# A change to a kernel

A Trainium2 kernel in Tile. Each change is traced through the code before it is run; then its result is given, and at the end why.

## The inputs

From the reference program:

~~~python
D_MODEL = 1024
BATCH = 1
SEQ = 512
DEPTH = 1
N_META = 16
BLOCK_Q = 128
RMS_EPS = 1e-6
MLA_HEADS = 16
MLA_Q_RANK = 256
MLA_KV_RANK = 128
MLA_NOPE_DIM = 64
MLA_ROPE_DIM = 32
MLA_V_DIM = 64
MLA_WIDTH = MLA_HEADS * MLA_V_DIM
MLA_SCALE = 1.0 / math.sqrt(MLA_NOPE_DIM + MLA_ROPE_DIM)
ROPE_THETA = 10000.0
FOX_HEADS = 16
FOX_HEAD_DIM = 64
FOX_WIDTH = FOX_HEADS * FOX_HEAD_DIM
FOX_SCALE = 1.0 / math.sqrt(FOX_HEAD_DIM)
IN_SPLITS = (MLA_Q_RANK, MLA_KV_RANK, MLA_ROPE_DIM, MLA_WIDTH,
             FOX_WIDTH, FOX_WIDTH, FOX_WIDTH, FOX_HEADS, FOX_WIDTH,
             D_MODEL, D_MODEL)
IN_WIDTH = sum(IN_SPLITS)
kernel_name = 'hybrid_mla_fox_gated_merge'
_drawn_inputs = setup_inputs
def setup_inputs(seed: int = 0) -> dict:
    key = jax.random.key(seed)
    ks = jax.random.split(key, 13)
    f32 = jnp.float32
    def gain(k, n):
        return 1.0 + 0.1 * jax.random.normal(k, (DEPTH, n), f32)
    def dense(k, fan_in, fan_out):
        return jax.random.normal(k, (DEPTH, fan_in, fan_out), f32) * fan_in ** -0.5
    return {
        'x': jax.random.normal(ks[0], (BATCH, SEQ, D_MODEL), f32),
        'meta_tokens': jax.random.normal(ks[1], (N_META, D_MODEL), f32),
        'pre_norm_g': gain(ks[2], D_MODEL),
        'w_in': dense(ks[3], D_MODEL, IN_WIDTH),
        'fox_forget_b': jax.random.uniform(ks[4], (DEPTH, FOX_HEADS), f32, 1.0, 4.0),
        'mla_q_norm_g': gain(ks[5], MLA_Q_RANK),
        'mla_kv_norm_g': gain(ks[6], MLA_KV_RANK),
        'w_uq': dense(ks[7], MLA_Q_RANK, MLA_HEADS * (MLA_NOPE_DIM + MLA_ROPE_DIM)),
        'w_ukv': dense(ks[8], MLA_KV_RANK, MLA_HEADS * (MLA_NOPE_DIM + MLA_V_DIM)),
        'w_br_mla': dense(ks[9], MLA_WIDTH, D_MODEL),
        'w_br_fox': dense(ks[10], FOX_WIDTH, D_MODEL),
        'w_out': dense(ks[11], D_MODEL, D_MODEL),
        'post_norm_g': gain(ks[12], D_MODEL),
    }
def setup_inputs(seed=0):
    import zlib
    import numpy as np
    out = dict(_drawn_inputs(seed))
    spreads = {}
    factors = {}
    for name, (base, spread) in spreads.items():
        noise = np.random.default_rng([zlib.crc32(name.encode()), seed]).standard_normal(out[name].shape)
        drawn = base * np.exp(spread * noise) if base else spread * noise
        out[name] = __import__('jax').numpy.asarray(drawn.astype(out[name].dtype))
    for name, factor in factors.items():
        out[name] = (out[name] * factor).astype(out[name].dtype)
    return out
~~~

## The kernel

This version passes the check below. Parts that the changes do not touch are left out, as marked.

~~~python
import math
from contextlib import ExitStack, nullcontext
import numpy as np
import concourse.bass as bass
import concourse.tile as tile
from concourse import mybir
from concourse.masks import make_identity
from concourse._compat import with_exitstack
F32 = mybir.dt.float32
F32R = mybir.dt.float32r
F16 = mybir.dt.float16
BF16 = mybir.dt.bfloat16
I32 = mybir.dt.int32
AF = mybir.ActivationFunctionType
ALU = mybir.AluOpType
AX = mybir.AxisListType
PSUM = bass.MemoryType.PSUM
DRAM = bass.MemoryType.DRAM
D = 1024
S = 512
META = 16
L = S + META
NH = 16
KD = D // 128
EPS = 1e-6
R_Q = 256
R_KV = 128
NOPE = 64
ROPE = 32
HD = 64
THETA = 10000.0
O_CQ, O_ZM, O_FQ, O_FK, O_FV, O_F, O_ZF, O_GA, O_GB = 0, 416, 1440, 2464, 3488, 4512, 4528, 5552, 6576
NSM = R_Q + R_KV + ROPE + NH
SC_MLA = 1.0 / math.sqrt(NOPE + ROPE)
SC_FOX = 1.0 / math.sqrt(HD)
NEG = -1.0e30
PSCALE = 512.0
GRP = ((0, 1, 2), (3,))
SF_STEP = 272
PN_STEP = 5
HALF = 272
ROW = 64
def f32(ap):
    return ap.bitcast(F32)
@with_exitstack
def block_kernel(ctx: ExitStack, tc: tile.TileContext, x, meta_tokens, pre_norm_g, w_in, fox_forget_b,
# ... lines 47 to 56 left out
    const = ctx.enter_context(tc.tile_pool(name="const", bufs=1))
    dram = ctx.enter_context(tc.tile_pool(name="dram", bufs=1, space=DRAM))
    ident = const.tile([128, 128], F32, tag="ident", name="ident")
    make_identity(nc, ident)
    eps_t = const.tile([128, 32], F32, tag="eps", name="eps_t")
    nc.gpsimd.memset(eps_t[:, 0:1], EPS)
    nc.gpsimd.memset(eps_t[:, 1:2], 4.0 * EPS)
    uT0 = [const.tile([128, KD, ROW + L - META], F32R, tag=n, name=n) for n in ("uTh", "uTl")]
    uTh, uTl = (t[:, :, ROW - META :] for t in uT0)
    padp = ctx.enter_context(tc.tile_pool(name="padp", bufs=1, side="right"))
    pad = padp.tile([128, 56], F32, tag="pad", name="pad")
    c_dram = dram.tile([NH, L], F32, tag="cdram", name="c_dram")
    qpe_dram = dram.tile([NH, 2, 2, 16, S], F32, tag="qpedram", name="qpe_dram")
    wp = ctx.enter_context(tc.tile_pool(name="wp", bufs=3))
    uid = [0]
    written, sums_out = [False], []
    behind, lead, exps, halved, lowered = [], [], [], {}, {}
    def dma(out, src, start=None):
        with tc.issue_after(sums_out[0]) if written[0] and sums_out else nullcontext():
            ins = (start or nc.sync.dma_start)(out=out, in_=src)
        if written[0]:
            tc.keep_in_program_order(ins)
        return ins.ins
    def mm(*a, **k):
        nc.tensor.matmul(*a, **k)
    def tps(*a):
        nc.tensor.transpose(*a)
    def split_lo(eng, lo, src, hi):
        return eng.tensor_tensor(out=lo, in0=src, in1=f32(hi), op=ALU.subtract)
    def wload(srcs):
        uid[0] += 1
        u = uid[0]
        raw = wp.tile([128, 1024], F32, tag="wraw", name=f"wraw{u}")
# ... lines 90 to 100 left out
        return u, raw, parts, n
    low = [nc.gpsimd]
    def wsplit(ld):
        u, raw, parts, n = ld
        wh, wl = (wp.tile([128, 1024], F32R, tag=t, name=f"{t}{u}") for t in ("wh", "wl"))
        with tc.issue_after(behind[0]) if behind else nullcontext():
            nc.scalar.copy(wh[:, :n], raw[:, :n])
        split_lo(low[0], wl[:, :n], raw[:, :n], wh[:, :n])
        return [(wh[:, o : o + w], wl[:, o : o + w]) for o, w in parts]
    def wunit(srcs):
        return wsplit(wload(srcs))
    def weights(srcs, wrap):
        st = {}
        def load():
            if "l" not in st:
                st["l"] = wload(srcs())
        def get():
            load()
            return wrap(wsplit(st["l"]))
        get.load = load
        return get
    def by_k(part, nk):
        h, l = (t.rearrange("p (k f) -> p k f", k=nk) for t in part)
        return (lambda k: h[:, k, :]), (lambda k: l[:, k, :])
    def passes(ps, wh, wl, ah, al, nk, sl):
        n = 0
        for k in range(nk):
            for w, a in ((wh, ah), (wh, al), (wl, ah)):
                mm(ps, w(k), a(k)[:, sl], start=(n == 0), stop=(n == 3 * nk - 1))
                n += 1
    thp = ctx.enter_context(tc.tile_pool(name="thp", bufs=5, side="right"))
    cctx = ExitStack()
    cqk = cctx.enter_context(tc.tile_pool(name="cqk", bufs=1))
    cTh = cqk.tile([128, 3, L], F32R, tag="cTh", name="cTh")
    cTl = cqk.tile([128, 3, L], F32R, tag="cTl", name="cTl")
    accp = ctx.enter_context(tc.tile_pool(name="accp", bufs=3, space=PSUM))
    def acc(name):
        return accp.tile([128, 512], F32, tag="acc", name=name)
    ths = {}
    def unit(name, getw, act, nk, sls, done):
        st = {}
        out = []
        def prep():
            if "w" not in st:
                st["w"] = getw()
            return True
        for i, sl in enumerate(sls):
            n = sl.stop - sl.start
            for k in range(nk):
                def fn(i=i, sl=sl, k=k, n=n):
                    if "b" not in st:
                        st["b"] = prep()
                        for load in getattr(out[0][1], "nxt", ()):
                            load()
                    if k == 0:
                        st["ps"] = acc(f"{name}{i}")
                    ps = st["ps"][:, :n]
                    (wh, wl), (ah, al) = st["w"], act(k)
                    for q, (w, a) in enumerate(((wh, ah), (wh, al), (wl, ah))):
                        mm(ps, w(k), a[:, sl], start=(k == 0 and q == 0), stop=(k == nk - 1 and q == 2))
                    if k == nk - 1:
                        done(i, ps)
# ... lines 163 to 167 left out
    REAL = [slice(META, L)]
    ALLT = [slice(0, HALF), slice(HALF, L)]
    def u_act(k):
        return uTh[:, k, :], uTl[:, k, :]
    def cq_act(k):
        return cTh[:, k, :], cTl[:, k, :]
    def ckv_act(k):
        return cTh[:, 2, :], cTl[:, 2, :]
    def win_w(off, i):
        return weights(lambda: [win[:, :, off + 128 * i : off + 128 * i + 128]], lambda w: by_k(w[0], KD))
    def run(steps):
        for _, fn in steps:
            fn()
    fctx = ExitStack()
    hlp = fctx.enter_context(tc.tile_pool(name="hlp", bufs=2))
    fx = fctx.enter_context(tc.tile_pool(name="fx", bufs=1))
    CT = fx.tile([128, L], F32R, tag="CT", name="CT")
    ONE = fx.tile([128, 128], F32R, tag="ONE", name="ONE")
    KP = [fx.tile([128, L], F32R, tag=n, name=n) for n in ("KPH", "KPL")]
    nc.vector.memset(f32(CT), 0.0)
    nc.vector.memset(f32(ONE), 0.0)
    for h in range(2):
        nc.vector.memset(f32(ONE[64 * h : 64 * h + 2, :]), 1.0)
    nc.gpsimd.memset(f32(KP[1]), 0.0)
    hls = {}
    def hl_done(key, n, w):
        def done(i, ps):
            if i == 0:
                hls[key] = hlp.tile([128, 2, n], F32R, tag=f"hl{key[0]}", name="hl" + "".join(map(str, key)))
            hl = hls[key]
            o = w * i
            w_ = min(w, n - o)
            with tc.high_priority(offset=30):
                halved[key, i] = nc.scalar.copy(hl[:, 0, o : o + w_], ps).ins
                lowered[key, i] = split_lo(nc.vector, hl[:, 1, o : o + w_], ps, hl[:, 0, o : o + w_]).ins
        return done
    def q_fox(pr):
        return unit(f"fq{pr}", win_w(O_FQ, pr), u_act, KD, REAL, hl_done(("q", 1, pr), S, S))
    def k_fox(pr):
        return unit(f"fk{pr}", win_w(O_FK, pr), u_act, KD, ALLT, hl_done(("k", 1, pr), L, HALF))
    lctx = ExitStack()
    with ExitStack() as ph:
        pa = ph.enter_context(tc.tile_pool(name="pa", bufs=2))
        pa1 = ph.enter_context(tc.tile_pool(name="pa1", bufs=1))
        pal = lctx.enter_context(tc.tile_pool(name="pal", bufs=1, side="right"))
        ppt = ph.enter_context(tc.tile_pool(name="ppt", bufs=2, space=PSUM))
        pps = ph.enter_context(tc.tile_pool(name="pps", bufs=2, space=PSUM, side="right"))
        warm = pa1.tile([1, 16], F32, tag="warm", name="warm")
# ... lines 216 to 218 left out
        def load_h(t):
            pool, tag = (wp, "wraw") if t < 3 else (pa, "ht")
            hts[t] = pool.tile([128, D], F32, tag=tag, name=f"ht{t}")
            if t == 0:
                for sl in halves:
                    nc.sync.dma_start(hts[t][:, sl], x2[0:128, sl])
            elif t < 4:
                nc.sync.dma_start(hts[t], x2[128 * t : 128 * t + 128])
            else:
                nc.sync.dma_start(hts[t][0:META], meta_tokens)
        load_h(0)
        g8 = pa1.tile([KD, 128], F32, tag="g8", name="g8")
        nc.sync.dma_start(g8, pre_norm_g[0].rearrange("(k p) -> k p", p=128))
        gcol = pa1.tile([128, KD], F32, tag="gcol", name="gcol")
        load_h(1)
        wsh = pa1.tile([128, KD, NSM], F32R, tag="wsh", name="wsh")
        wsl = pa1.tile([128, KD, NSM], F32R, tag="wsl", name="wsl")
        wsr = []
        nsm0 = NSM - NH
        for c in range(4):
            r = pa.tile([128, 2, NSM], F32, tag="wsr", name=f"wsr{c}", bufs=4)
            nc.sync.dma_start(r[:, :, 0:nsm0], win[:, 2 * c : 2 * c + 2, 0:nsm0])
            nc.sync.dma_start(r[:, :, nsm0:], win[:, 2 * c : 2 * c + 2, O_F : O_F + NH])
            wsr.append(r)
        def small_hi(c, copy):
            return copy(wsh[:, 2 * c : 2 * c + 2, :], wsr[c])
        def small_lo(c, eng):
            cs = slice(2 * c, 2 * c + 2)
            return eng.tensor_tensor(out=wsl[:, cs, :], in0=wsr[c], in1=f32(wsh[:, cs, :]), op=ALU.subtract)
        for t in (2, 4, 3):
            load_h(t)
        gq = pa1.tile([128, R_Q + R_KV], F32, tag="gq", name="gq")
        nc.sync.dma_start(gq[:, 0:R_Q], mla_q_norm_g[0:1].broadcast_to([128, R_Q]))
        nc.sync.dma_start(gq[:, R_Q:], mla_kv_norm_g[0:1].broadcast_to([128, R_KV]))
        rt = pa1.tile([128, 5, 4, 16], F32, tag="rt", name="rt")
        nc.sync.dma_start(rt, rope_tok)
        fb = pa1.tile([NH, 1], F32, tag="fb", name="fb")
        nc.sync.dma_start(fb, fox_forget_b.rearrange("a h -> h a"))
        fa = pal.tile([NH, 3, L], F32, tag="fa", name="fa")
        nc.gpsimd.memset(fa[:, 2], 0.0)
        fT = pal.tile([NH, L], F32, tag="fT", name="fT")
        def rstd(dst, ss, n, epsc, rows, pin=lambda ins: ins):
            pin(nc.scalar.activation(dst, ss, AF.Sqrt, bias=eps_t[:rows, epsc : epsc + 1], scale=1.0 / n))
            pin(nc.vector.reciprocal(dst, dst))
        hns, sts, pts0, squared = {}, {}, {}, {}
        def squares(t, pin):
            rows = 128 if t < 4 else META
            ht = hts[t]
            hn = hns[t] = pa.tile([128, D], F32, tag="hn", name=f"hn{t}", bufs=3)
            st1 = sts[t] = pa.tile([128, 16], F32, tag="st1", name=f"st1_{t}")
            if t == 0:
                for i, sl in enumerate(halves):
                    pin(nc.scalar.activation(hn[:, sl], ht[:, sl], AF.Square, accum_out=st1[:, 2 + i : 3 + i]))
                pin(nc.vector.tensor_scalar(out=st1[:, 0:1], in0=st1[:, 2:3], scalar1=1.0 / D, scalar2=EPS, op0=ALU.mult,
                                            op1=ALU.add))
                pin(nc.scalar.activation(st1[:, 1:2], st1[:, 3:4], AF.Sqrt, bias=st1[:, 0:1], scale=1.0 / D))
                pin(nc.vector.reciprocal(st1[:, 1:2], st1[:, 1:2]))
            else:
                pin(nc.scalar.activation(hn[:rows], ht[:rows], AF.Square, accum_out=st1[:rows, 0:1]))
                rstd(st1[:rows, 1:2], st1[:rows, 0:1], D, 0, rows, pin)
        def scaled(t, pin):
            rows = 128 if t < 4 else META
            for sl in halves if t == 0 else [slice(0, D)]:
                pin(nc.vector.tensor_scalar(out=hns[t][:rows, sl], in0=hts[t][:rows, sl], scalar1=sts[t][:rows, 1:2],
                                            scalar2=None, op0=ALU.mult))
        def turn(t):
            rows = 128 if t < 4 else META
            for half in range(2):
                pt = acc(f"pt{t}_{half}").rearrange("p (a b) -> p a b", a=4) if t in (1, 4) else \
                    ppt.tile([128, 4, 128], F32, tag="pt", name=f"pt{t}_{half}")
                pts0[t, half] = pt
                for kk in range(4):
                    k = 4 * half + kk
                    tps(pt[:, kk, :rows], hns[t][:rows, 128 * k : 128 * k + 128], ident[:rows, :rows])
        def turned(t, lo, ks, pin):
            rows, d0 = (128, META + 128 * t) if t < 4 else (META, 0)
            for k in ks:
                src = pts0[t, k // 4][:, k % 4, :rows]
                hi, gk = uTh[:, k, d0 : d0 + rows], gcol[:, k : k + 1]
                if lo:
                    pin(nc.vector.scalar_tensor_tensor(out=uTl[:, k, d0 : d0 + rows], in0=src, scalar=gk, in1=f32(hi),
                                                       op0=ALU.mult, op1=ALU.subtract))
                else:
                    pin(nc.scalar.activation(hi, src, AF.Copy, scale=gk))
        def turned_all(t):
            rows, d0 = (128, META + 128 * t) if t < 4 else (META, 0)
            for half in range(2):
                um = pa.tile([128, 4, 16], F32, tag="um", name=f"um{t}_{half}")
                ks, ts = slice(4 * half, 4 * half + 4), slice(d0, d0 + rows)
                nc.vector.tensor_tensor(out=um, in0=pts0[t, half][:, :, :rows], op=ALU.mult,
                                        in1=gcol[:, ks].unsqueeze(2).broadcast_to([128, 4, rows]))
                nc.scalar.copy(uTh[:, ks, ts], um)
                split_lo(nc.vector, uTl[:, ks, ts], um, uTh[:, ks, ts])
        psms = {}
        def small(t, which, ks=range(KD)):
            d0, q0 = (META + 128 * t, 0) if t < 4 else (0, R_Q)
            if t not in psms:
                psms[t] = acc("psm4")[:, 0:NSM] if t == 4 else pps.tile([128, NSM], F32, tag="psm", name=f"psm{t}")
            ts = slice(d0, d0 + 128)
            for k in ks:
                for q, (u, w) in enumerate(((uTh, wsh), (uTl, wsh), (uTh, wsl))):
                    if q in which:
                        mm(psms[t][:, q0:], u[:, k, ts], w[:, k, q0:], start=(k == 0 and q == 0),
                           stop=(k == KD - 1 and q == 2))
        def back(t):
            rows, d0, q0 = (128, META + 128 * t, 0) if t < 4 else (META, 0, R_Q)
            psm = psms[t]
            sm = pa.tile([128, NSM], F32, tag="sm", name=f"sm{t}")
            st2 = pa.tile([128, 16], F32, tag="st2", name=f"st2_{t}")
            k0 = R_Q + R_KV
            both = [(a, b, i) for a, b, i in ((0, R_Q, 0), (R_Q, k0, 1)) if a >= q0]
            for a, b, i in both:
                squared[t] = nc.scalar.activation(sm[:rows, a:b], psm[:rows, a:b], AF.Square, scale=(b - a) ** -0.5,
                                                  accum_out=st2[:rows, i : i + 1]).ins
            tm = pa.tile([128, 2, 2, 16], F32, tag="tm", name=f"tm{t}")
            for i in range(2):
                for cs in range(2):
                    nc.vector.tensor_tensor(out=tm[:rows, i, cs], in0=psm[:rows, k0 + 16 * i : k0 + 16 * i + 16],
                                            in1=rt[:rows, t, 2 * i + cs], op=ALU.mult)
            nc.vector.tensor_tensor(out=sm[:rows, k0 : k0 + 32].rearrange("p (a b) -> p a b", a=2), in0=tm[:rows, 0],
                                    in1=tm[:rows, 1], op=ALU.add)
            rstd(st2[:rows, 2 + both[0][2] : 4], st2[:rows, both[0][2] : 2], 1, 0, rows)
            nc.scalar.copy(sm[:rows, k0 + 32 :], psm[:rows, k0 + 32 :])
            for a, b, i in both:
                nc.vector.scalar_tensor_tensor(out=sm[:rows, a:b], in0=psm[:rows, a:b], scalar=st2[:rows, 2 + i : 3 + i],
                                               in1=gq[:rows, a:b], op0=ALU.mult, op1=ALU.mult)
            return sm
        def latent(t, sm):
            rows, d0, q0 = (128, META + 128 * t, 0) if t < 4 else (META, 0, R_Q)
            k0 = R_Q + R_KV
            pc = pps.tile([128, 4, 128], F32, tag="pc", name=f"pc{t}", bufs=1)
            i0 = q0 // 128
            for i in range(i0, 3):
                tps(pc[:, i, :rows], sm[:rows, 128 * i : 128 * i + 128], ident[:rows, :rows])
            tps(pc[0 : ROPE + NH, 3, :rows], sm[:rows, k0:NSM], ident[:rows, :rows])
            ds = slice(d0, d0 + rows)
            with tc.high_priority(offset=60):
                nc.scalar.copy(cTh[:, i0:3, ds], pc[:, i0:3, :rows])
                nc.scalar.copy(KP[0][0:ROPE, ds], pc[0:ROPE, 3, :rows])
                nc.scalar.activation(fT[:, ds], pc[ROPE : ROPE + NH, 3, :rows], AF.Identity, bias=fb)
                split_lo(nc.vector, cTl[:, i0:3, ds], pc[:, i0:3, :rows], cTh[:, i0:3, ds])
                split_lo(nc.vector, KP[1][0:ROPE, ds], pc[0:ROPE, 3, :rows], KP[0][0:ROPE, ds])
        order = tc.manual_schedule(engines={mybir.EngineType.PE})
        ph.enter_context(order)
        pin = tc.keep_in_program_order
        free = lambda ins: ins
        spun = acc("spun")
        for _ in range(10):
            mm(spun, ONE, CT[:, 0:512], start=True, stop=True)
        gps = ppt.tile([128, 4, 128], F32, tag="pt", name="gps")
        tps(gps[:, 0, 0:KD], g8, ident[0:KD, 0:KD])
        squares(0, pin)
        scaled(0, pin)
        pin(nc.vector.tensor_copy(gcol, gps[:, 0, 0:KD]))
        turn(0)
        for _ in range(4):
            mm(spun, ONE, CT[:, 0:512], start=True, stop=True)
        squares(1, pin)
        scaled(1, pin)
        for c in range(3):
            pin(small_hi(c, nc.gpsimd.tensor_copy))
        turned(0, 0, range(KD), pin)
        small(0, (0,), range(2))
        turn(1)
        turned(0, 1, range(KD), pin)
        pin(small_lo(0, nc.gpsimd))
        turned(1, 0, range(KD), pin)
        turned(1, 1, range(KD), pin)
        pin(small_hi(3, nc.scalar.copy))
        small(0, (1,), range(2))
        small(0, (0, 1), range(2, 6))
        small(1, (0, 1), range(6))
        small(0, (0, 1), range(6, KD))
        small(1, (0, 1), range(6, KD))
        for c in (1, 2, 3):
            pin(small_lo(c, nc.vector))
        squares(2, pin)
        scaled(2, pin)
        squares(4, pin)
        scaled(4, pin)
        squares(3, pin)
        scaled(3, pin)
        small(0, (2,))
        sms = {0: back(0)}
        turn(2)
        turn(4)
        small(1, (2,))
        turned_all(4)
        turned(2, 0, range(KD), free)
        turned(2, 1, range(KD), free)
        sms[1] = back(1)
        three, first_half, second_half = (0, 1, 2), range(KD // 2), range(KD // 2, KD)
        small(4, three)
        sms[4] = back(4)
        latent(0, sms[0])
        turn(3)
        turned(3, 0, range(KD), free)
        turned(3, 1, range(KD), free)
        small(2, three, first_half)
        latent(1, sms[1])
        small(2, three, second_half)
        sms[2] = back(2)
        small(3, three, first_half)
        latent(4, sms[4])
        small(3, three, second_half)
        sms[3] = back(3)
        latent(2, sms[2])
# ... lines 426 to 429 left out
        nc.scalar.activation(fa[:, 0], fT, AF.Abs)
        nc.scalar.activation(fa[:, 0], fa[:, 0], AF.Exp, scale=-1.0)
        nc.scalar.activation(fa[:, 0], fa[:, 0], AF.Ln, bias=1.0)
        nc.vector.scalar_tensor_tensor(out=fa[:, 1], in0=fT, scalar=0.0, in1=fa[:, 0], op0=ALU.min, op1=ALU.subtract)
        run(qk[7:])
        with tc.issue_after(lowered[("k", 1, 0), 1]):
            nc.vector.tensor_tensor_scan(out=fa[:, 0], data0=fa[:, 1], data1=fa[:, 2], initial=0.0, op0=ALU.add,
                                         op1=ALU.add)
        ch = pal.tile([NH, 2, L], F32R, tag="ch", name="ch")
        with tc.issue_after(halved[("k", 1, 0), 1]):
            nc.scalar.activation(ch[:, 0], fa[:, 0], AF.Copy, scale=-1.0 / SC_FOX)
            nc.scalar.activation(pad[0:1, 0:1], eps_t[0:1, 0:1], AF.Exp)
        nc.vector.scalar_tensor_tensor(out=ch[:, 1], in0=fa[:, 0], scalar=-1.0 / SC_FOX, in1=f32(ch[:, 0]),
                                       op0=ALU.mult, op1=ALU.subtract)
        for i in range(2):
            for h in range(2):
                nc.sync.dma_start(f32(CT[64 * h + i : 64 * h + i + 1, :]), f32(ch[h : h + 1, i]))
        nc.gpsimd.tensor_scalar(out=fa[:, 2], in0=fa[:, 0], scalar1=-1.0 / SC_FOX, scalar2=None, op0=ALU.mult)
        sums_out.append(nc.sync.dma_start(c_dram, fa[:, 2]).ins)
    gctx = ctx.enter_context(ExitStack())
    PAIRED = [i + 4 * j for i in range(4) for j in range(2)]
    gates = [(i, 1) for i in range(KD)] + [(i, 0) for i in PAIRED]
    def gate_unit():
        i, br = gates.pop(0)
        def done(_, ps):
            ths[i, br] = thp.tile([128, L], F32, tag="th", name=f"th{i}{br}")[:, 0:S]
            nc.scalar.activation(ths[i, br], ps, AF.Tanh, scale=0.5)
        return unit(f"pg{i}{br}", win_w((O_GA, O_GB)[br], i), u_act, KD, REAL, done)
    with ExitStack() as att:
        att.enter_context(tc.manual_schedule(engines={mybir.EngineType.PE}))
        ac = att.enter_context(tc.tile_pool(name="ac", bufs=1))
        aw = att.enter_context(tc.tile_pool(name="aw", bufs=2))
        stp = att.enter_context(tc.tile_pool(name="stp", bufs=4, space=PSUM))
        ovp = att.enter_context(tc.tile_pool(name="ovp", bufs=1, space=PSUM))
        cb = [[thp.tile([128, L], F32, tag="th", name=f"cb{n}{h}") for h in range(2)] for n in "pm"]
        QP = ac.tile([128, S], F32R, tag="QP", name="QP")
        maskt = ac.tile([128, L + 16], BF16, tag="maskt", name="maskt")
        nc.gpsimd.memset(maskt, 0.0)
        nc.gpsimd.affine_select(out=maskt[:, 400:L], in_=maskt[:, 400:L], pattern=[[-1, 128]], base=0,
                                channel_multiplier=1, compare_op=ALU.is_ge, fill=NEG)
        pn = [ac.tile([128, n, 2, 128], F16, tag=f"pn{g}", name=f"pn{g}") for g, n in enumerate((17, 9))]
        ptt = ac.tile([128, 18, 512], F16, tag="pt", name="pt")
        pts = [ptt.rearrange("p (t h) c -> p h t c", h=2)[:, h] for h in range(2)]
        vh = ac.tile([128, 9, 128], F16, tag="vh", name="vh")
        vps = [ac.tile([128, 9, 128], F16, tag=f"vp{s}", name=f"vp{s}") for s in range(2)]
        nc.gpsimd.memset(vh[:, 0], 0.0)
        for b in range(4):
            nc.gpsimd.memset(pn[b // 3][:, PN_STEP * b % 15], 0.0)
        gT = []
        wuqh = wuq.rearrange("p k (h e) -> p k h e", e=NOPE + ROPE)
        def load_qp(pr):
            dma(f32(QP), qpe_dram[2 * pr : 2 * pr + 2].rearrange("h i x f s -> (h i x f) s"))
        def q_mla(pr):
            ld = []
            def load():
                if not ld:
                    ld.append(wload([wuq[:, :, 192 * pr : 192 * pr + 192], wukv[:, 256 * pr : 256 * pr + 256]]))
            def get():
                load()
                u, raw, _, _ = ld[0]
                wh, wl = (wp.tile([128, 1024], F32R, tag=t, name=f"{t}{u}") for t in ("wh", "wl"))
                cuts = [(raw[:, 0:384].rearrange("p (b e) -> p b e", e=96)[:, :, 0:NOPE], lambda t: t[:, 0:256].rearrange("p (b e) -> p b e", e=NOPE)),
                        (raw[:, 384:640].rearrange("p (h a e) -> p a h e", h=2, a=2), lambda t: t[:, 256:512].rearrange("p (a h e) -> p a h e", a=2, h=2))]
                for src, to in cuts:
                    with tc.issue_after(behind[0]) if behind else nullcontext():
                        nc.scalar.copy(to(wh), src)
                for src, to in cuts:
                    split_lo(nc.gpsimd, to(wl), src, to(wh))
                w = mw[pr] = [(wh[:, o : o + 128], wl[:, o : o + 128]) for o in range(0, 512, 128)]
                return (lambda k: w[k][0]), (lambda k: w[k][1])
            get.load = load
            halves = hl_done(("q", 0, pr), S, S)
            def q_done(i, ps):
                halves(i, ps)
                if pr:
                    load_qp(pr)
            return unit(f"mq{pr}", get, cq_act, 2, REAL, q_done)
        def pe_unit(g):
            def room():
                if g == 0:
                    return [ptt[:, 8 * n : 8 * n + 8].rearrange("p a b -> p (a b)").bitcast(F32).rearrange("p (c s) -> p c s", c=4)
                            for n in range(2)]
                return gT[0][:, 4:8], gT[1][:, 4:8]
            def results(x):
                if g == 0:
                    return gT[x][:, 4:6]
                return room()[x][:, 2:4]
# ... lines 517 to 519 left out
            w = {}
            def half(xi, ws=None):
                if ws:
                    w[0] = ws
                return (lambda k: w[0][2 * xi + k][0]), (lambda k: w[0][2 * xi + k][1])
            def srcs():
                if g:
                    tc.keep_in_program_order(nc.sync.dma_start(room()[0][:, 0:2], rope_pe))
                return [wuqh[:, k, 8 * g : 8 * g + 8, NOPE + 16 * x : NOPE + 16 * x + 16]
                        for x in range(2) for k in range(2)]
            for xi in range(2):
                get = (lambda: half(1)) if xi else weights(srcs, lambda ws: half(0, ws))
                def done(i, ps, xi=xi):
                    r0, tt = room()
                    for cs in range(2):
                        nc.vector.tensor_tensor(out=tt[:, 2 * xi + cs], in0=ps, in1=r0[:, cs], op=ALU.mult)
                out += unit(f"ppe{g}{xi}", get, cq_act, 2, REAL, done)
            def rest(x):
                tt, rr = room()[1], results(x)
                nc.gpsimd.tensor_tensor(out=tt[:, x], in0=tt[:, x], in1=tt[:, 3 - x], op=(ALU.subtract, ALU.add)[x])
                hi, lo = rr[:, 0], rr[:, 1]
                nc.gpsimd.tensor_copy(hi.bitcast(F32R), tt[:, x])
                split_lo(nc.gpsimd, lo.bitcast(F32R), tt[:, x], hi)
                if g:
                    store(x, 0, 8)
# ... lines 545 to 549 left out
            def store(x, a, b):
                for i in range(2):
                    dma(qpe_dram[8 * g + a : 8 * g + b, i, x], results(x)[16 * a : 16 * b, i])
            return out, rest, store
        mw = {}
        def k_mla(pr):
            return unit(f"mk{pr}", lambda: by_k(mw[pr][2], 1), ckv_act, 1, ALLT, hl_done(("k", 0, pr), L, HALF))
        vsc = {}
        def v_unit(br, pr):
            st = {}
            if br == 0:
                get = lambda: by_k(mw[pr][3], 1)
                nk, act = 1, ckv_act
            else:
                get, nk, act = win_w(O_FV, pr), KD, u_act
            def done(i, ps):
                if i == 0:
                    st["sc"] = aw.tile([128, 16], F32, tag="vsc", name=f"vsc{br}{pr}", bufs=4)
                    st["ps"] = ps
                sc = st["sc"]
                nc.vector.tensor_reduce(out=sc[:, i : i + 1], in_=ps, op=ALU.max, axis=AX.X, apply_absolute_value=True)
                if i == 0:
                    return
                nc.vector.tensor_scalar(out=sc[:, 2:3], in0=sc[:, 0:1], scalar1=sc[:, 1:2], scalar2=None, op0=ALU.max)
                nc.vector.tensor_single_scalar(out=sc[:, 2:3].bitcast(I32), in_=sc[:, 2:3].bitcast(I32),
                                               scalar=0x7F800000, op=ALU.bitwise_and)
                nc.vector.tensor_scalar(out=sc[:, 2:3], in0=sc[:, 2:3], scalar1=2.0 ** -100, scalar2=2.0 ** -14,
                                        op0=ALU.max, op1=ALU.mult)
                nc.vector.reciprocal(sc[:, 3:4], sc[:, 2:3])
                nc.gpsimd.tensor_scalar(out=sc[:, 4:5], in0=sc[:, 2:3], scalar1=0.5 / PSCALE, scalar2=None, op0=ALU.mult)
                lead = st["ps"][:, 0:META]
                nc.scalar.activation(vh[:, 0, 0:64].rearrange("p (r c) -> p r c", c=32)[:, :, 0:META],
                                     lead.unsqueeze(1).broadcast_to([128, 2, META]), AF.Copy, scale=sc[:, 3:4])
                parts = [(vh[:, 0, 64 : 64 + META], lead, vh[:, 0, 0:META])]
                for q, p in enumerate((st["ps"][:, META:], ps)):
                    p = p.rearrange("p (j c) -> p j c", c=128)
                    hi, lo = (vh[:, 4 * q + 1 : 4 * q + 5].rearrange("p (j l) c -> p j l c", l=2)[:, :, l] for l in range(2))
                    nc.scalar.activation(hi, p, AF.Copy, scale=sc[:, 3:4])
                    parts.append((lo, p, hi))
                for lo, p, hi in parts:
                    nc.vector.scalar_tensor_tensor(out=lo, in0=p, scalar=sc[:, 3:4], in1=hi, op0=ALU.mult, op1=ALU.subtract)
                vsc[br, pr] = sc[:, 4:5]
            def tr():
                dma(vps[br], vh.rearrange("p t c -> p (t c)"), nc.sync.dma_start_transpose)
            return unit(f"v{br}{pr}", get, act, nk, ALLT, done), [(0, tr)]
        sils = {}
        def z_unit(br, pr):
            def done(i, pz):
                sil = aw.tile([128, S], F32, tag="sil", name=f"sil{br}{pr}")
                with tc.high_priority(offset=60):
                    ins = nc.scalar.activation(sil, pz, AF.Tanh, scale=0.5)
                    nc.vector.scalar_tensor_tensor(out=sil, in0=sil, scalar=1.0, in1=pz, op0=ALU.add, op1=ALU.mult)
                if written[0] and not br:
                    behind.append(ins.ins)
                sils[br, pr] = sil
            return unit(f"z{br}{pr}", win_w((O_ZM, O_ZF)[br], pr), u_act, KD, REAL, done)
        def attention(br, pr):
            scale = (SC_MLA, SC_FOX)[br]
            nm_ = f"{br}{pr}"
            q, k = hls["q", br, pr], hls["k", br, pr]
            def sets(h, b, c0, w):
                hs = slice(64 * h, 64 * h + 64)
                qs, ks = slice(128 * b, 128 * b + 128), slice(c0, c0 + w)
                out = [(q[hs, i, qs], k[hs, j, ks]) for i, j in ((0, 0), (1, 0), (0, 1))]
                if br:
                    return out if pr else out + [(ONE[hs], CT[hs, ks])]
                return out + [(QP[hs, qs], KP[i][hs, ks]) for i in range(2)]
            sums, sfs = {}, {}
            exps[:] = [None, None]
            def sf_of(h, b):
                o, n = SF_STEP * (b % 3), 144 + 128 * b
                return sfs[b // 3][:, h, o : o + n]
            last_set = (4, 2 if pr else 3)[br]
            def added(h, b, c0, c1):
                if not (br and pr):
                    return [(c0, c1, maskt[:, 384 - 128 * b + c0 : 384 - 128 * b + c1])]
                d = META + 128 * b if b else 0
                return [(a, e, cb[n][h][:, a:e]) for n, a, e in ((0, c0, min(c1, d)), (1, max(c0, d), c1)) if a < e]
            def scores(g):
                banks = (((0, 0, 144, 0), (1, 0, 272, 144)), ((2, 0, 400, 0),)) if g == 0 else \
                    (((3, 0, HALF, 0),), ((3, HALF, L - HALF, 0),))
                def fn():
                    if g == 0:
                        for t in ("nb", "su", "ri"):
                            sums[t] = aw.tile([128, 2, 4], F32, tag=t, name=f"{t}{nm_}")
                    sfs[g] = aw.tile([128, 2, (2 * SF_STEP + 400, L)[g]], F32, tag=f"sf{g}", name=f"sf{nm_}{g}", bufs=1)
                    for ib, parts in enumerate(banks):
                        ps = [stp.tile([128, 512], F32, tag="st", name=f"st{nm_}{g}{ib}{h}") for h in range(2)]
                        for b, c0, w, o in parts:
                            for i, ops in enumerate(zip(*(sets(h, b, c0, w) for h in range(2)))):
                                for h, (Q, K) in enumerate(ops):
                                    mm(ps[h][:, o : o + w], Q, K, start=(i == 0), stop=(i == last_set))
                        for b, c0, w, o in parts:
                            for h in range(2):
                                nb = sums["nb"][:, h, b : b + 1]
                                for a, e, in1 in added(h, b, c0, c0 + w):
                                    with tc.high_priority(offset=100):
                                        nc.vector.tensor_tensor_reduce(
                                            out=sf_of(h, b)[:, a:e], in0=ps[h][:, o + a - c0 : o + e - c0],
                                            in1=in1, scale=-scale, scalar=3.0e38 if a == 0 else nb,
                                            op0=ALU.add, op1=ALU.min, accum_out=nb)
                    with tc.high_priority(offset=60):
                        for b in GRP[g]:
                            for h in range(2):
                                sf = sf_of(h, b)
                                exps[g] = nc.scalar.activation(sf, sf, AF.Exp, bias=sums["nb"][:, h, b : b + 1],
                                                               scale=-1.0, accum_out=sums["su"][:, h, b : b + 1]).ins
                return fn
            def norm(g):
                def fn():
                    b0, nb_ = GRP[g][0], len(GRP[g])
                    su, ri = (sums[t][:, :, b0 : b0 + nb_] for t in ("su", "ri"))
                    nc.vector.tensor_scalar(out=su, in0=su, scalar1=1.0 / PSCALE, scalar2=None, op0=ALU.mult)
                    nc.vector.reciprocal(ri, su)
                    mt = aw.tile([128, 2, nb_, META], F32, tag=f"mt{g}", name=f"mt{nm_}{g}", bufs=1)
                    src = sfs[g][:, :, 0 : SF_STEP * nb_].rearrange("p h (b c) -> p h b c", b=nb_)[:, :, :, 0:META]
                    dst = pn[g][:, 0 : PN_STEP * nb_].rearrange("p (b t) h c -> p h b t c", b=nb_)[:, :, :, 0]
                    nc.gpsimd.tensor_tensor(out=mt, in0=src, in1=ri.unsqueeze(3).broadcast_to([128, 2, nb_, META]),
                                            op=ALU.mult)
                    hi, lo, hi2 = (dst[:, :, :, 32 * i : 32 * i + META] for i in range(3))
# ... lines 670 to 687 left out
            def values():
                po = ovp.tile([128, 512], F32, tag="ov", name=f"ov{nm_}")
                ph = [po[64 * h : 64 * h + 64] for h in range(2)]
                for h in range(2):
                    mm(ph[h], vps[br][0:80, 0, 64 * h : 64 * h + 64], pts[h][0:80, 0], start=True, stop=False)
                for j in range(4):
                    for i, (v, p) in enumerate(((0, 0), (0, 1), (1, 0))):
                        for h in range(2):
                            mm(ph[h][:, 128 * j :], vps[br][:, 1 + 2 * j + v, 64 * h : 64 * h + 64], pts[h][:, 1 + 2 * j + p, 128 * j :], start=False,
                               stop=(j == 3 and i == 2))
                nc.vector.scalar_tensor_tensor(out=gT[br][:, pr, :], in0=po, scalar=vsc[br, pr], in1=sils[br, pr],
                                               op0=ALU.mult, op1=ALU.mult)
            return scores(0), scores(1), norm(0), norm(1), values
        def stores(a, b):
            written[0] = True
            for x in range(2):
                store0(x, a, b)
            written[0] = False
        def bias(pr):
            for h in range(2):
                nc.sync.dma_start(cb[0][h], c_dram[2 * pr + h : 2 * pr + h + 1].broadcast_to([128, L]))
        def masked_bias():
            for h in range(2):
                plain, masked = cb[0][h], cb[1][h]
                with tc.issue_after(lead[0]):
                    nc.gpsimd.tensor_copy(masked[:, 0:META], plain[:, 0:META])
                    nc.gpsimd.affine_select(out=masked[:, META:].rearrange("p (b c) -> p b c", c=128),
                                            in_=plain[:, META:].rearrange("p (b c) -> p b c", c=128),
                                            pattern=[[0, 4], [-1, 128]], base=0, channel_multiplier=1,
                                            compare_op=ALU.is_ge, fill=NEG)
        def in_order():
            written[0] = True
        stages = [(br, pr) for pr in range(NH // 2) for br in (1, 0)]
        vts = {}
        def feed(br, pr):
            q = (q_mla, q_fox)[br](pr)
            k = (k_mla, k_fox)[br](pr)
            v, vts[br, pr] = v_unit(br, pr)
            return q, k, v
        def ahead(steps):
            fns = [fn for _, fn in steps if hasattr(fn, "load")]
            for n, fn in enumerate(fns):
                fn.nxt = [f.load for f in fns[n + 1 : n + 4]]
# ... lines 731 to 734 left out
        first = pe0 + v + [(0, in_order)] + g[:4]
# ... lines 736 to 761 left out
        gpool = gctx.enter_context(tc.tile_pool(name="gpool", bufs=1, side="right"))
        gT += [gpool.tile([128, KD, S], F32, tag=n, name=n) for n in ("gT0", "gT1")]
# ... lines 764 to 826 left out
    with ExitStack() as mg:
        mg.enter_context(tc.manual_schedule(engines={mybir.EngineType.PE}))
        m1 = mg.enter_context(tc.tile_pool(name="m1", bufs=1, side="right"))
        mgg = ExitStack()
        m2 = mgg.enter_context(tc.tile_pool(name="m2", bufs=1))
        HK = KD // 2
        gh, gl = (m2.tile([128, KD, S], F32R, tag=n, name=n) for n in ("gh", "gl"))
        tb = [m1.tile([128, HK, 512], F32, tag=f"tb{n}", name=f"tb{n}") for n in range(4)]
        a1 = [m1.tile([128, HK, 256], F32R, tag=n, name=n) for n in ("a1h", "a1l")]
        a2 = [m1.tile([128, HK, S], F32R, tag=n, name=n) for n in ("a2h", "a2l")]
        mx = gT[0]
        sh, sl = ([t.rearrange("p k s -> p (k s)")[:, 1024 * j : 1024 * j + 1024].rearrange("p (k s) -> p k s", k=HK)
                   for j in range(4)] for t in uT0)
        def halved_g(br):
            for k in range(KD):
                nc.scalar.copy(gh[:, k], gT[br][:, k])
                split_lo(nc.vector, gl[:, k], gT[br][:, k], gh[:, k])
        def py(i, br):
            def get():
                return by_k(wunit([wbr[br][:, :, 128 * i : 128 * i + 128]])[0], KD)
            def done(_, ps):
                nc.vector.scalar_tensor_tensor(out=gT[br][:, i], in0=ths[i, br], scalar=1.0, in1=ps, op0=ALU.add, op1=ALU.mult)
            run(unit(f"py{i}{br}", get, lambda k: (gh[:, k, :], gl[:, k, :]), KD, [slice(0, S)], done))
            if br:
                return
            nc.vector.tensor_tensor(out=mx[:, i], in0=mx[:, i], in1=gT[1][:, i], op=ALU.add)
            src, (h, l) = (mx[:, i, 0:256], [t[:, i] for t in a1]) if i < HK else (mx[:, i], [t[:, i - HK] for t in a2])
            nc.scalar.copy(h, src)
            split_lo(nc.vector, l, src, h)
        def tsum(n, half):
            ks = slice(2 * half, 2 * half + 2)
            t11, t12, t22, t21 = (t[:, ks] for t in tb)
            out, a, b = ((t11, t12, t11), (t12, t22, t12), (t22, t22, t11), (t21, t21, t22))[n]
            nc.vector.tensor_tensor(out=out, in0=a, in1=b, op=ALU.subtract)
        def ssum(ks):
            kt = slice(ks.start + HK, ks.stop + HK)
            m11, m21, m12, m22 = mx[:, ks, 0:256], mx[:, ks, 256:512], mx[:, kt, 0:256], mx[:, kt, 256:512]
            for o, p, q, op in ((m22, m21, m22, ALU.add), (m21, m11, m21, ALU.subtract), (m11, m22, m11, ALU.subtract),
                                (m12, m12, m11, ALU.subtract)):
                nc.vector.tensor_tensor(out=o, in0=p, in1=q, op=op)
            for x, h, l in zip((m22, m11, m21, m12), sh, sl):
                nc.scalar.copy(h[:, ks], x)
                split_lo(nc.vector, l[:, ks], x, h[:, ks])
# ... lines 870 to 883 left out
        for _ in range(4):
# ... lines 885 to 896 left out
        o1 = mg.enter_context(tc.tile_pool(name="o1", bufs=1))
        op5 = mg.enter_context(tc.tile_pool(name="op5", bufs=5, space=PSUM))
        yo, xr = (o1.tile([128, 4, D], F32, tag=n, name=n) for n in ("yo", "xr"))
        gp = o1.tile([128, D], F32, tag="gp", name="gp")
        ss = pad[:, 16:32].rearrange("p (t n) -> p t n", t=4)
        jk = op5.tile([128, 512], F32, tag="po", name="jk")
# ... lines 903 to 906 left out
        def plain(kb, n, c):
            k0 = HK * kb + 2 * c
            return by_k(wunit([wout[:, k0 : k0 + 2, 512 * n : 512 * n + 512]])[0], 2)
        def summed(n, c):
            uid[0] += 1
            raw = tb[n][:, 2 * c : 2 * c + 2].rearrange("p k f -> p (k f)")
            return by_k(wsplit((uid[0], raw, [(0, 1024)], 1024))[0], 2)
        def block(ps, a, t0, w, c, r, first, last, cs=slice(0, 512)):
            q = 0
            for kk in range(2):
                k = 2 * c + kk
                ts = slice(t0 + 128 * r, t0 + 128 * r + 128)
                for x, b in ((a[0], w[0]), (a[1], w[0]), (a[0], w[1])):
                    mm(ps[r][:, cs], x[:, k, ts], b(kk)[:, cs], start=(first and c == 0 and q == 0), stop=(last and c == 1 and q == 5),
                       skip_group_check=True)
                    q += 1
        def product(ps, a, t0, getw, first, last):
            for c in range(2):
                w = getw(c)
                for r in range(2):
                    block(ps, a, t0, w, c, r, first, last)
        def squares_of(src, t, n, w=512):
            nc.scalar.activation(jk[:, :w], src, AF.Square, accum_out=ss[:, t, n : n + 1])
        def first_sum(t, n):
            nc.vector.tensor_scalar(out=ss[:, t, 2:3], in0=ss[:, t, n : n + 1], scalar1=1.0 / D, scalar2=4.0 * EPS,
                                    op0=ALU.mult, op1=ALU.add)
        def scaled_g(t, sl, src=None):
            nc.vector.tensor_tensor(out=yo[:, t, sl], in0=yo[:, t, sl] if src is None else src, in1=gp[:, sl], op=ALU.mult)
        def finish_t(t, n, order):
            nc.scalar.activation(ss[:, t, 3:4], ss[:, t, n : n + 1], AF.Sqrt, bias=ss[:, t, 2:3], scale=1.0 / D)
            nc.vector.reciprocal(ss[:, t, 3:4], ss[:, t, 3:4])
            for sl_ in order:
                nc.vector.scalar_tensor_tensor(out=yo[:, t, sl_], in0=yo[:, t, sl_], scalar=ss[:, t, 3:4],
                                               in1=xr[:, t, sl_], op0=ALU.mult, op1=ALU.add)
                nc.sync.dma_start(out2[128 * t : 128 * t + 128, sl_], yo[:, t, sl_])
        X, Z = ([op5.tile([128, 512], F32, tag="po", name=f"{n}{r}") for r in range(2)] for n in "xz")
        Y = [acc(f"y{r}") for r in range(2)]
# ... lines 944 to 986 left out
_INS = ['x', 'meta_tokens', 'pre_norm_g', 'w_in', 'fox_forget_b', 'mla_q_norm_g', 'mla_kv_norm_g', 'w_uq', 'w_ukv',
        'w_br_mla', 'w_br_fox', 'w_out', 'post_norm_g']
_OUTS = [((1, S, D), 'float32')]
def _rope_tables():
    half = ROPE // 2
    inv = np.float32(THETA) ** (-np.arange(half, dtype=np.float32) / np.float32(half))
    ang = np.arange(L, dtype=np.float32)[:, None] * inv[None, :].astype(np.float32)
    cos, sin = np.cos(ang).astype(np.float32), np.sin(ang).astype(np.float32)
    tok = np.zeros((128, 5, 4, half), np.float32)
    for t in range(5):
        p0, n = (META + 128 * t, 128) if t < 4 else (0, META)
        c, s = cos[p0 : p0 + n], sin[p0 : p0 + n]
        tok[:n, t] = np.stack([c, s, -s, c], axis=1)
    pe = np.stack([np.tile(cos[META:].T, (8, 1)), np.tile(sin[META:].T, (8, 1))], axis=1)
    return {'rope_tok': tok, 'rope_pe': np.ascontiguousarray(pe)}
def kernel(**inputs):
# ... lines 1003 to 1009 left out
    for name in _INS + ['rope_tok', 'rope_pe']:
        a = np.ascontiguousarray(inputs[name] if name in inputs else tables[name])
        arrays[f"in_{name}_dram"] = a
        args.append(nc.dram_tensor(f"in_{name}_dram", a.shape, _mybir.dt.from_np(a.dtype), kind="ExternalInput").ap())
    for i, (shape, dtype) in enumerate(_OUTS):
        dt = _mybir.dt.from_np(np.dtype(dtype))
        args.append(nc.dram_tensor(f"out_{i}_dram", shape, dt, kind="ExternalOutput").ap())
# ... lines 1017 to 1021 left out
~~~

## The check

Each version is built for the chip and then run in the instruction-level simulator with its race detector on. The run must end, and the outputs must be finite and agree with the reference within bounds. A version can fail by a data race, a semaphore race, a deadlock, NaN or inf, wrong values, a read of memory that it has not written, or a refusal by the build. The simulator fills memory that was never written with NaN and refuses most reads of bytes that still belong to an earlier tile. Tile gives a tile its slot at its first write; tiles of one tag take their slots in the order in which the code first writes them, while other ready work may be reordered; a deadlock over slots is found when the kernel is built.

## Change 1, to the kernel above

~~~diff
--- before.py
+++ after.py
@@ -240,8 +240,8 @@
             nc.sync.dma_start(r[:, :, 0:nsm0], win[:, 2 * c : 2 * c + 2, 0:nsm0])
             nc.sync.dma_start(r[:, :, nsm0:], win[:, 2 * c : 2 * c + 2, O_F : O_F + NH])
             wsr.append(r)
-        def small_hi(c, copy):
-            return copy(wsh[:, 2 * c : 2 * c + 2, :], wsr[c])
+        def small_hi(k, copy):
+            return copy(wsh[:, k, :], wsr[k // 2][:, k % 2, :])
         def small_lo(c, eng):
             cs = slice(2 * c, 2 * c + 2)
             return eng.tensor_tensor(out=wsl[:, cs, :], in0=wsr[c], in1=f32(wsh[:, cs, :]), op=ALU.subtract)
@@ -261,16 +261,22 @@
             pin(nc.scalar.activation(dst, ss, AF.Sqrt, bias=eps_t[:rows, epsc : epsc + 1], scale=1.0 / n))
             pin(nc.vector.reciprocal(dst, dst))
         hns, sts, pts0, squared = {}, {}, {}, {}
-        def squares(t, pin):
+        def squares(t, pin, between=lambda: None):
             rows = 128 if t < 4 else META
             ht = hts[t]
             hn = hns[t] = pa.tile([128, D], F32, tag="hn", name=f"hn{t}", bufs=3)
             st1 = sts[t] = pa.tile([128, 16], F32, tag="st1", name=f"st1_{t}")
-            if t == 0:
+            if t < 2:
                 for i, sl in enumerate(halves):
-                    pin(nc.scalar.activation(hn[:, sl], ht[:, sl], AF.Square, accum_out=st1[:, 2 + i : 3 + i]))
+                    sums = st1[:, 2 + i : 3 + i]
+                    if t and i == 0:
+                        pin(nc.vector.tensor_tensor_reduce(out=hn[:, sl], in0=ht[:, sl], in1=ht[:, sl], scale=1.0, scalar=0.0,
+                                                           op0=ALU.mult, op1=ALU.add, accum_out=sums))
+                    else:
+                        pin(nc.scalar.activation(hn[:, sl], ht[:, sl], AF.Square, accum_out=sums))
                 pin(nc.vector.tensor_scalar(out=st1[:, 0:1], in0=st1[:, 2:3], scalar1=1.0 / D, scalar2=EPS, op0=ALU.mult,
                                             op1=ALU.add))
+                between()
                 pin(nc.scalar.activation(st1[:, 1:2], st1[:, 3:4], AF.Sqrt, bias=st1[:, 0:1], scale=1.0 / D))
                 pin(nc.vector.reciprocal(st1[:, 1:2], st1[:, 1:2]))
             else:
@@ -313,12 +319,12 @@
         def small(t, which, ks=range(KD)):
             d0, q0 = (META + 128 * t, 0) if t < 4 else (0, R_Q)
             if t not in psms:
-                psms[t] = acc("psm4")[:, 0:NSM] if t == 4 else pps.tile([128, NSM], F32, tag="psm", name=f"psm{t}")
+                psms[t] = acc("psm4") if t == 4 else pps.tile([128, 512], F32, tag="psm", name=f"psm{t}")
             ts = slice(d0, d0 + 128)
             for k in ks:
                 for q, (u, w) in enumerate(((uTh, wsh), (uTl, wsh), (uTh, wsl))):
                     if q in which:
-                        mm(psms[t][:, q0:], u[:, k, ts], w[:, k, q0:], start=(k == 0 and q == 0),
+                        mm(psms[t][:, q0:NSM], u[:, k, ts], w[:, k, q0:], start=(k == 0 and q == 0),
                            stop=(k == KD - 1 and q == 2))
         def back(t):
             rows, d0, q0 = (128, META + 128 * t, 0) if t < 4 else (META, 0, R_Q)
@@ -330,7 +336,7 @@
             for a, b, i in both:
                 squared[t] = nc.scalar.activation(sm[:rows, a:b], psm[:rows, a:b], AF.Square, scale=(b - a) ** -0.5,
                                                   accum_out=st2[:rows, i : i + 1]).ins
-            tm = pa.tile([128, 2, 2, 16], F32, tag="tm", name=f"tm{t}")
+            tm = psm[:, NSM : NSM + 64].rearrange("p (i c f) -> p i c f", i=2, c=2)
             for i in range(2):
                 for cs in range(2):
                     nc.vector.tensor_tensor(out=tm[:rows, i, cs], in0=psm[:rows, k0 + 16 * i : k0 + 16 * i + 16],
@@ -338,7 +344,7 @@
             nc.vector.tensor_tensor(out=sm[:rows, k0 : k0 + 32].rearrange("p (a b) -> p a b", a=2), in0=tm[:rows, 0],
                                     in1=tm[:rows, 1], op=ALU.add)
             rstd(st2[:rows, 2 + both[0][2] : 4], st2[:rows, both[0][2] : 2], 1, 0, rows)
-            nc.scalar.copy(sm[:rows, k0 + 32 :], psm[:rows, k0 + 32 :])
+            nc.scalar.copy(sm[:rows, k0 + 32 :], psm[:rows, k0 + 32 : NSM])
             for a, b, i in both:
                 nc.vector.scalar_tensor_tensor(out=sm[:rows, a:b], in0=psm[:rows, a:b], scalar=st2[:rows, 2 + i : 3 + i],
                                                in1=gq[:rows, a:b], op0=ALU.mult, op1=ALU.mult)
@@ -363,31 +369,40 @@
         pin = tc.keep_in_program_order
         free = lambda ins: ins
         spun = acc("spun")
-        for _ in range(10):
-            mm(spun, ONE, CT[:, 0:512], start=True, stop=True)
+        def spin(n):
+            for _ in range(n):
+                mm(spun, ONE, CT[:, 0:512], start=True, stop=True)
+        spin(7)
         gps = ppt.tile([128, 4, 128], F32, tag="pt", name="gps")
         tps(gps[:, 0, 0:KD], g8, ident[0:KD, 0:KD])
+        spin(2)
         squares(0, pin)
         scaled(0, pin)
         pin(nc.vector.tensor_copy(gcol, gps[:, 0, 0:KD]))
         turn(0)
-        for _ in range(4):
-            mm(spun, ONE, CT[:, 0:512], start=True, stop=True)
-        squares(1, pin)
+        spin(2)
+        squares(1, pin, lambda: turned(0, 0, [0], pin))
         scaled(1, pin)
-        for c in range(3):
-            pin(small_hi(c, nc.gpsimd.tensor_copy))
-        turned(0, 0, range(KD), pin)
+        for k in range(0, KD, 2):
+            pin(small_hi(k, nc.gpsimd.tensor_copy))
+        pin(small_lo(0, nc.gpsimd))
+        turned(0, 0, (1, 2), pin)
+        pin(small_hi(1, nc.scalar.copy))
+        turned(0, 0, range(3, KD), pin)
+        pin(small_hi(3, nc.scalar.copy))
         small(0, (0,), range(2))
         turn(1)
         turned(0, 1, range(KD), pin)
-        pin(small_lo(0, nc.gpsimd))
-        turned(1, 0, range(KD), pin)
+        turned(1, 0, range(4), pin)
+        pin(small_hi(5, nc.scalar.copy))
+        turned(1, 0, range(4, KD), pin)
+        pin(small_hi(7, nc.scalar.copy))
         turned(1, 1, range(KD), pin)
-        pin(small_hi(3, nc.scalar.copy))
         small(0, (1,), range(2))
-        small(0, (0, 1), range(2, 6))
-        small(1, (0, 1), range(6))
+        small(0, (0, 1), range(2, 4))
+        small(1, (0, 1), range(2))
+        small(0, (0, 1), range(4, 6))
+        small(1, (0, 1), range(2, 6))
         small(0, (0, 1), range(6, KD))
         small(1, (0, 1), range(6, KD))
         for c in (1, 2, 3):
~~~

### Trace

1. The diff, hunk by hunk:
   - `small_hi` goes from a pair `c` to a single `k`: destination `wsh[:, k, :]`, source `wsr[k // 2][:, k % 2, :]`. `small_lo` keeps its pair slice.
   - `squares` gains `between`, and its two-half branch now covers t = 0 and 1; half 0 of t = 1 moves to VectorE. Touches `hn`, `st1`.
   - `small` allocates 512 columns (tag "psm", or `acc`) and the matmul writes `q0:NSM`.
   - `back` puts `tm` in columns NSM to NSM+64 of `psm`; the copy of the forget columns ends at NSM.
   - The prologue reorders: 11 warm-up matmuls, not 14; `turned(0, 0, ...)` in three pieces; `small_hi` split over GpSimd and ScalarE; `small_lo(0)` moved up; the `small` calls for t = 0 and 1 interleaved differently.

2. Coverage of `wsh`. GpSimd runs `for k in range(0, KD, 2)`: k = 0, 2, 4, 6. ScalarE takes k = 1, 3, 5, 7 in four separate calls. For k = 5 the source is `wsr[2][:, 1, :]`, which is input row block 5, as `win[:, 2 * c : 2 * c + 2, ...]` with c = 2 loads blocks 4 and 5. For k = 7 it is `wsr[3][:, 1, :]`, block 7. All eight are eventually written once from the right source.

3. Is each `wsh` block written before its readers in program order? The traced order after `scaled(1, pin)` is:
   - `small_hi(0)`, `small_hi(2)`, `small_hi(4)`, `small_hi(6)` on GpSimd;
   - `pin(small_lo(0, nc.gpsimd))`;
   - `turned(0, 0, (1, 2), pin)`;
   - `pin(small_hi(1, nc.scalar.copy))`.

   `small_lo(0)` has `cs = slice(0, 2)`, so it reads `f32(wsh[:, 0:2, :])`: blocks 0 and 1. Block 0 has been written by GpSimd. Block 1 has its only write two lines later, on ScalarE.

4. Could something else have written `wsh[:, 1, :]` earlier? `wsh` is made by `pa1.tile(...)` in a pool of one buffer, with no memset printed for it. In the printed lines only `small_hi` writes it. In the old code `small_hi(0, nc.gpsimd.tensor_copy)` wrote blocks 0 and 1 together, ahead of `small_lo(0)`; the new `small_hi(0)` writes block 0 alone.

5. Could the scheduler put the ScalarE copy first? Dependencies are taken from access history in program order. When `small_lo(0)` is traced, block 1 has no writer, so no read-after-write edge arises. When `small_hi(1)` is traced, `small_lo(0)` is an earlier reader, so the edge is write-after-read: the ScalarE copy waits for the GpSimd subtraction. Both are also pinned. On every schedule the subtraction reads block 1 before it exists: 128 partitions by 432 fp32 values.

6. Where does the result go? `wsl[:, 1, :]` is `wsr[0][:, 1, :]` minus never-written bytes, which the simulator fills with NaN. `small_lo` for c = 1, 2, 3 does not rewrite block 1. `small(0, (2,))` multiplies `wsl` block 1 into `psms[0]`, so every token tile would be spoiled if the run went that far. The later pairs are sound: `small_lo(1)`, `(2)` and `(3)` come after `small_hi(3)`, `(5)` and `(7)`.

7. `squares(1)`. VectorE multiplies `ht[:, sl]` by itself with scale 1.0 and sums into `st1[:, 2:3]` from 0.0. ScalarE puts half 1 in `st1[:, 3:4]`. Then `st1[:, 0:1]` is sum0/D + EPS, and Sqrt of sum1/D plus that bias gives the same root mean square. The `between` callback runs `turned(0, 0, [0], pin)`, whose `gcol` and `pts0[0, 0]` are written by `tensor_copy(gcol, ...)` and `turn(0)` above. The pieces [0], (1, 2) and 3 to 7 cover all eight k, and the low part `turned(0, 1, range(KD), pin)` follows them. This closes on those lines.

8. PSUM space. NSM = 256 + 128 + 32 + 16 = 432, so `tm` occupies columns 432 to 495 of 512: 64 values, matching 2 × 2 × 16. The tile grows from 1728 to 2048 bytes, but PSUM tiles are padded to one bank, so 3 (`accp`) + 2 (`ppt`) + 2 (psm) + 1 (pc) remains 8 banks. The matmul output stays at `q0:432`, so `tm` columns are written only by VectorE, before the add that reads them.

9. New operands of that add. It takes `in0=tm[:rows, 0]` and `in1=tm[:rows, 1]`, and both now lie in PSUM. The Trainium skill's PSUM page says a VectorE instruction may take at most one tensor input from PSUM; given two, trn2 reads the second as zeros and reports no error. That breaks the rope sum: for output half 0 only `tm[:, 0, 0]` would survive, dropping the other product. The four multiplications before it are legal, with `psm` in PSUM and `rt` in SBUF. Whether the builder refuses the add is not shown by any printed line; on the chip this is a wrong value, not an error. It is a second, independent fault.

10. Could sharing the bank between `tm` and the ScalarE reads of `psm` collide? The ScalarE Square reads columns 0 to 383 and VectorE writes 432 to 495 of the same bank. Tile serialises same-bank accesses of two engines within a tensor, so that concern closes.

11. Interleaved accumulation. t = 0 and t = 1 use different psm buffers, hence different banks, so the start of t = 1 does not clear t = 0's bits. For product 0, t = 0 covers k 0 to 1 with (0,), then 2 to 3, 4 to 5 and 6 to 7; product 1 for k 0 to 1 comes from `(1,)`. t = 1 covers 0 to 1, 2 to 5 and 6 to 7. Each (k, q) is issued once, the start first and the stop in `small(t, (2,))`. The warm-up count only changes how often `spun` is overwritten, since every call has start and stop set.

12. Weighing. The add with two PSUM inputs is a rule break whose detection at build is not established. The subtraction `small_lo(0)` over `wsh[:, 0:2, :]` before `small_hi(1)` is certain on every schedule and is executed before `back(0)`. It is a read of never-written SBUF. NaN downstream is its consequence, and a build refusal over the PSUM pair is the main alternative. The expected first failure is the read of unwritten memory.

Verdict before the run: it reads memory that it has not written, or goes out of bounds (chance of passing: 3 in 100).

### Result

The version was refused by the build.

~~~text
AssertionError: tensor_tensor: in0 and in1 cannot both be in PSUM; an instruction reads at most one non-scalar input from PSUM (copy one to SBUF first)
  line 1033, in kernel: block_kernel(tc, *args)
  line 417, in block_kernel: sms = {0: back(0)}
  line 344, in back: nc.vector.tensor_tensor(out=sm[:rows, k0 : k0 + 32].rearrange("p (a b) -> p a b", a=2), in0=tm[:rows, 0],
~~~

## Trying a fix

Step 9 found it: in the `back(0)` add, `in0` and `in1` are the two halves of `tm`, both in PSUM. One half has to come from SBUF; the other may stay in `psm`. Steps 3 to 5's fault remains behind it: `small_lo(0)` must follow `small_hi(1)`.

~~~diff
--- before.py
+++ after.py
@@ -337,11 +337,12 @@
                 squared[t] = nc.scalar.activation(sm[:rows, a:b], psm[:rows, a:b], AF.Square, scale=(b - a) ** -0.5,
                                                   accum_out=st2[:rows, i : i + 1]).ins
-            tm = psm[:, NSM : NSM + 64].rearrange("p (i c f) -> p i c f", i=2, c=2)
+            tm = [psm[:, NSM : NSM + 32].rearrange("p (c f) -> p c f", c=2),
+                  pa.tile([128, 2, 16], F32, tag="tm", name=f"tm{t}")]
             for i in range(2):
                 for cs in range(2):
-                    nc.vector.tensor_tensor(out=tm[:rows, i, cs], in0=psm[:rows, k0 + 16 * i : k0 + 16 * i + 16],
+                    nc.vector.tensor_tensor(out=tm[i][:rows, cs], in0=psm[:rows, k0 + 16 * i : k0 + 16 * i + 16],
                                             in1=rt[:rows, t, 2 * i + cs], op=ALU.mult)
-            nc.vector.tensor_tensor(out=sm[:rows, k0 : k0 + 32].rearrange("p (a b) -> p a b", a=2), in0=tm[:rows, 0],
-                                    in1=tm[:rows, 1], op=ALU.add)
+            nc.vector.tensor_tensor(out=sm[:rows, k0 : k0 + 32].rearrange("p (a b) -> p a b", a=2), in0=tm[0][:rows],
+                                    in1=tm[1][:rows], op=ALU.add)
             rstd(st2[:rows, 2 + both[0][2] : 4], st2[:rows, both[0][2] : 2], 1, 0, rows)
             nc.scalar.copy(sm[:rows, k0 + 32 :], psm[:rows, k0 + 32 : NSM])
@@ -386,7 +387,7 @@
         for k in range(0, KD, 2):
             pin(small_hi(k, nc.gpsimd.tensor_copy))
-        pin(small_lo(0, nc.gpsimd))
         turned(0, 0, (1, 2), pin)
         pin(small_hi(1, nc.scalar.copy))
+        pin(small_lo(0, nc.gpsimd))
         turned(0, 0, range(3, KD), pin)
         pin(small_hi(3, nc.scalar.copy))
~~~

The add now takes one input from PSUM and one from SBUF, and `small_lo(0)` reads blocks 0 and 1 after both are written. The new SBUF tile holds 32 values per partition, half of the kernel's former `tm`, so space should suffice. GpSimd's own order is unchanged; its subtraction gains a wait on ScalarE, which waits for nothing of GpSimd's there. A scheduling fault in the regrouped prologue remains possible, but no printed line shows one. Chance of passing: 87 in 100.

The patched version passed the check.

The run confirms that the build accepts the add and that the check passes; the patched version was not run on a chip. The patch cures the fault, since one half of `tm` now comes from SBUF. It gives up that half of the move to PSUM, and it makes the subtraction wait for ScalarE's copy of block 1, which the subtraction has to read. The moved `small_lo(0)` was not tested alone, so it is not proven by itself.

## Why change 1 failed

The rule is the one that step 9 quotes from the Trainium skill's PSUM page: a VectorE instruction takes at most one tensor input from PSUM. For this `tensor_tensor` the builder applies it as the instruction is created. Before the change `tm` was an SBUF tile from `pa`, so the add had no PSUM input, and each multiplication had only `psm`.

On a chip. The build refuses this version, so no program exists and nothing reaches a chip.

The trace in hindsight. Step 9 reached the cause and quoted the limit, but left open whether the builder objects. Step 12 then ranked by execution order: "is executed before `back(0)`". The refusal comes while instructions are being created, so nothing executes, and a fault that shows only in a run has to wait behind any refusal. The check lists a refusal by the build among the ways to fail. That the builder holds this particular check is confirmed only by the message.

Steps 3 to 5 describe a real defect in the printed order of `small_lo(0)` and `small_hi(1)`. No version with that defect reached the simulator, and the patched version no longer has it.

Step 6 says every token tile would be spoiled through `psms[0]`; that accumulator serves only t = 0. The others would be reached because their own `small` calls also read block 1 of `wsl`. The bank count in step 8 and the 432 columns recount correctly.

To carry over. When a change moves a scratch tile from SBUF into PSUM, check every later VectorE instruction that reads it together with another PSUM tensor, a second slice of it included, because two PSUM tensor inputs are not allowed; a pointer scalar does not count. Rank an operand the build can refuse ahead of a fault that only execution shows.
